# A change to a kernel

A Trainium2 kernel in raw Bass. Each change is traced through the code before it is run; then its result is given, and at the end why.

## The inputs

From the reference program:

~~~python
D_MODEL = 1024
BATCH = 1
SEQ = 512
DEPTH = 2
N_MIXERS = 2
N_SSD_LAYERS = (DEPTH + N_MIXERS - 1) // N_MIXERS
N_LRU_LAYERS = DEPTH // N_MIXERS
SSD_EXPAND = 2
SSD_D_INNER = SSD_EXPAND * D_MODEL
SSD_HEADDIM = 64
SSD_HEADS = SSD_D_INNER // SSD_HEADDIM
SSD_GROUPS = 4
SSD_HPG = SSD_HEADS // SSD_GROUPS
SSD_D_STATE = 128
SSD_CONV = 4
SSD_CHUNK = 128
SSD_CONV_DIM = SSD_D_INNER + 2 * SSD_GROUPS * SSD_D_STATE
SSD_IN_DIM = SSD_D_INNER + SSD_CONV_DIM + SSD_HEADS
LRU_WIDTH = 1280
LRU_HEADS = 10
LRU_BLOCK = LRU_WIDTH // LRU_HEADS
LRU_CONV = 4
LRU_C = 8.0
D_FF = 4 * D_MODEL
FFN_CONV = 3
EPS = 1e-6
N_EVEN = (DEPTH + 1) // 2
N_ODD = DEPTH // 2
HGRN_DIM = D_MODEL // 2
HGRN_HEAD_DIM = 128
HGRN_HEADS = HGRN_DIM // HGRN_HEAD_DIM
HGRN_CHUNK = 64
S5_DIM = D_MODEL - HGRN_DIM
S5_GROUP = 16
S5_GROUPS = S5_DIM // S5_GROUP
S5_STATE = 64
S5_DT_MIN = 1e-3
S5_DT_MAX = 1e-1
EVEN_IN = 4 * HGRN_DIM + S5_DIM
MLA_HEADS = 8
MLA_Q_RANK = 384
MLA_KV_RANK = 256
def setup_inputs(seed=0):
    out = dict(first_inputs(seed))
    for name, value in second_inputs(seed + 1).items():
        if name != "x":
            out[name + "_2"] = value
    return out
def setup_inputs(seed=0):
    import zlib
    import numpy as np
    out = dict(_drawn_inputs(seed))
    spreads = {}
    factors = {'ssd_conv_b': 3.292,
     'lru_b_gx': 8.0,
     'lru_b_ga': 8.0,
     'lru_b_out': 3.267,
     'ffn_conv_b': 3.815,
     'norm_mix_g_2': 6.161,
     'norm_ffn_g_2': 5.36,
     'final_norm_g_2': 8.309,
     'hgrn_lb_logits_2': 3.295,
     'hgrn_norm_g_2': 8.0,
     's5_a_re_2': 64.0,
     's5_a_im_2': 64.0,
     's5_log_dt_2': 64.0,
     's5_b_re_2': 64.0,
     's5_b_im_2': 64.0,
     's5_c_re_2': 64.0,
     's5_c_im_2': 64.0,
     's5_b_glu_2': 46.584,
     'mla_q_norm_g_2': 8.0,
     'mla_kv_norm_g_2': 8.0,
     'ffn_conv_b_2': 7.817}
    for name, (base, spread) in spreads.items():
        noise = np.random.default_rng([zlib.crc32(name.encode()), seed]).standard_normal(out[name].shape)
        drawn = base * np.exp(spread * noise) if base else spread * noise
        out[name] = __import__('jax').numpy.asarray(drawn.astype(out[name].dtype))
    for name, factor in factors.items():
        out[name] = (out[name] * factor).astype(out[name].dtype)
    return out
~~~

## The kernel

This version passes the check below. Parts that the changes do not touch are left out, as marked.

~~~python
import math
from contextlib import ExitStack
import numpy as np
import concourse.bass as bass
from concourse import mybir
from concourse.alu_op_type import AluOpType as ALU
ACT = mybir.ActivationFunctionType
F32 = mybir.dt.float32
F32R = mybir.dt.float32r
I32 = mybir.dt.int32
AX = mybir.AxisListType
P = 128
T = 512
D = 1024
KD = D // P
# ... lines 16 to 30 left out
RING = 5
# ... lines 32 to 64 left out
UNITS = _n
# ... lines 66 to 90 left out
def wait(eng, sem, value):
    if not isinstance(value, int) or value > 0:
        eng.wait_ge(sem, value)
class Chain:
    def __init__(self, eng, sem, n=0):
        self.eng, self.sem, self.n = eng, sem, n
    def __call__(self, ins):
        ins.then_inc(self.sem, 1)
        self.n += 1
        return self.n
    def sync(self):
        self.eng.wait_ge(self.sem, self.n)
# ... lines 103 to 106 left out
def build_program(nc, dram, out_dram):
    ctx = ExitStack()
    with ctx:
# ... lines 110 to 119 left out
        BIG, M_, H_ = place["big"], place["m"], place["h"]
# ... lines 121 to 128 left out
        eps = at("eps", place["eps"], [P, 1])
        xT = at("xT", place["x"], [P, KD, T])
        h_hi = at("h_hi", H_, [P, KD, T], F32R)
        h_lo = at("h_lo", H_ + 16 * KB, [P, KD, T], F32R)
        mT = at("mT", M_, [P, KD, T])
# ... lines 134 to 136 left out
        SCR = BIG + 76 * KB
        sqb = at("sqb", SCR, [P, 2, T])
        ntmp = at("ntmp", SCR + 4 * KB, [P, 2, T])
        rms = at("rms", SCR + 8 * KB, [P, T])
        inv = at("inv", SCR + 10 * KB, [P, T])
        nacc = at("nacc", place["nacc"], [P, T])
        ipre = at("ipre", place["ipre"], [P, T])
# ... lines 144 to 228 left out
        stat = at("stat", SCR + 8 * KB, [P, 4, 32])
        bank = [ctx.enter_context(nc.psum_tensor(f"bank{b}", [P, T], F32)) for b in range(8)]
        def sem(name):
            return ctx.enter_context(nc.semaphore(name))
        w_in = [sem(f"w_in{s}") for s in range(RING)]
        hi_done = sem("hi_done")
        split_done = sem("split_done")
        done = sem("done")
        bank_free = [sem(f"bank_free{b}") for b in range(6)]
        c_in, c_rest = sem("c_in"), sem("c_rest")
        x_in = [sem(f"x_in{k}") for k in range(0, KD, 2)]
        consts = sem("consts")
# ... lines 241 to 247 stand in the diff
            act = nc.scalar
            if u >= UNITS:
                return
            s = u % RING
            w(act, w_in[s], 16 * (u // RING + 1))
            if u >= RING:
                w(act, done, UNIT_END[u - RING])
            act.activation(whi[:, s, 0:WIDTH[u]], raw[:, s, 0:WIDTH[u]], ACT.Copy).then_inc(hi_done, 1)
        class Stage:
            def __init__(self, name, ks, q, p):
                self.name, self.ks, self.q, self.p = name, ks, q, p
                self.u0, self.part0 = UNIT0[name], PART0[name]
# ... lines 260 to 263 left out
            def split_ahead(self, k):
                split_hi(self.u0 + k + RING)
            def unit_ready(self, eng, k):
                w(eng, done, UNIT_END[self.u0 + k])
# ... lines 268 to 322 left out
        stage = {name: Stage(name, KS.get(name, (8,)), q, p) for name, _, q, p in TILES}
        def col(name, k=0, n=1):
            c = COL[name] + k
            if isinstance(c, int):
                return cols[:, c:c + n]
            return cols[:, bass.ds(c, n)]
        class Norm:
            count = dict(sq=0, rms=0, t=0, hi=0)
            def __init__(self, K, src, gain, n, mode, hi=None, lo=None, squared=None):
                c = Norm.count
                self.squared = squared or src
                self.K, self.src, self.gain, self.n, self.mode = K, src, gain, n, mode
                self.hi, self.lo = hi, lo
                self.sq0, self.r0, self.t0, self.h0 = c["sq"], c["rms"], c["t"], c["hi"]
                c["sq"] += K
                c["rms"] += 1
                c["t"] += K
                if mode == "split":
                    c["hi"] += K
            def act(self, act, ready):
                for k in range(self.K):
                    ready(act, k)
                    w(act, n_mm, self.sq0 + k - 1)
                    act.activation(sqb[:, (self.sq0 + k) % 2, :], self.squared(k), ACT.Square).then_inc(n_sq, 1)
                w(act, n_mm, self.sq0 + self.K)
                w(act, n_inv, self.r0)
                act.activation(rms[:], bank[7][:], ACT.Sqrt, bias=eps[:], scale=1.0 / self.n).then_inc(n_rms, 1)
                if self.mode == "split":
                    for k in range(self.K):
                        w(act, n_t, self.t0 + k + 1)
                        act.activation(self.hi(k), ntmp[:, (self.t0 + k) % 2, :], ACT.Copy).then_inc(n_hi, 1)
# ... lines 354 to 358 left out
            def dve(self, dve):
                w(dve, n_rms, self.r0 + 1)
                w(dve, n_t, self.t0)
                dve.reciprocal(inv[:], rms[:]).then_inc(n_inv, 1)
                w(dve, n_inv, self.r0 + 1)
                def low(k):
                    w(dve, n_hi, self.h0 + k + 1)
                    dve.tensor_tensor(self.lo(k), ntmp[:, (self.t0 + k) % 2, :], self.hi(k).bitcast(F32),
                                      ALU.subtract).then_inc(n_lo, 1)
                for k in range(self.K):
# ... lines 369 to 373 left out
                    dst = self.src(k) if self.mode == "final" else ntmp[:, b, :]
# ... lines 375 to 378 left out
                if self.mode == "split":
                    low(self.K - 1)
            def lo_ready(self, pe, k):
                w(pe, n_lo, self.h0 + k + 1)
        def in_x(k):
            return xT[:, k, :]
        def in_m(k):
            return mT[:, k, :]
        def out_h(k):
            return h_hi[:, k, :]
        def out_hl(k):
            return h_lo[:, k, :]
        def rhs_h(kt):
            return h_hi[:, kt, :], h_lo[:, kt, :]
        class Stat:
            count = 0
            def __init__(self):
                self.i = Stat.count
                Stat.count += 1
            def square(self, act, k, src):
                if k == 0:
                    w(act, s_acc, 6 * self.i)
                elif k == 1:
                    w(act, s_mm, self.i)
# ... lines 403 to 412 stand in the diff
                    w(pool, s_mm, self.i)
                    pool.tensor_tensor(nacc[:], sqb[:, 0, :], sqb[:, 1, :], ALU.add).then_inc(s_acc, 1)
                else:
                    pool.wait_ge(s_acc, 6 * self.i + j)
                    pool.tensor_tensor(nacc[:], nacc[:], sqb[:, (j + 1) % 2, :], ALU.add).then_inc(s_acc, 1)
            def pe(self, pe):
                pe.wait_ge(s_acc, 6 * self.i + 6)
                w(pe, s_rms, self.i)
# ... lines 421 to 429 stand in the diff
            count = 0
            def __init__(self, gain):
# ... lines 432 to 492 stand in the diff
        class FFN:
            count = 0, 0
            def __init__(self, f, pairs, kind, prm, pre_norm):
                self.f, self.pairs, self.kind, self.prm, self.norm = f, pairs, kind, prm, pre_norm
                self.up = [stage[f"f{f}_up{a}"] for a in range(2)]
                self.dn = [stage[f"f{f}_dn{a}"] for a in range(2)]
                self.u, self.tap, self.c1, self.cv, self.prod, self.hi = ffn_sems
                self.taps = 2 if kind == "gelu" else 1
                self.p0, self.v0 = FFN.count
                self.prev = [0, pairs[0]]
                FFN.count = self.p0 + sum(pairs), self.v0 + sum(pairs) * self.taps
                self.per = 4 * self.taps
            def prm_col(self, j, c):
                return col(self.prm, j * self.per + c)
            def pe(self, pe):
                for a in range(2):
                    up, dn = self.up[a], self.dn[a]
# ... lines 510 to 513 left out
                    for t in range(KD):
                        dn.pe_tile(pe, t, lambda kt: (act_hi[:, kt, :], act_lo[:, kt, :]),
                                   (lambda kt: up.freed(pe, 2 * kt + 1)) if t == 0 else None)
            def act(self, act, down=None):
                func = ACT.Gelu_apprx_tanh if self.kind == "gelu" else ACT.Silu
                for a in range(2):
                    up, dn, prev = self.up[a], self.dn[a], self.prev[a]
                    for j in range(self.pairs[a]):
                        e, n = j % 2, self.v0 + (j + prev) * self.taps
                        i = self.p0 + j + prev
                        bg, bv = up.bank(2 * j), up.bank(2 * j + 1)
                        act.wait_ge(self.u, i * 2 + 1)
                        act.activation(bg[:], tg[:, e, :], ACT.Identity, bias=self.prm_col(j + prev, 3),
                                       scale=self.prm_col(j + prev, 2)).then_inc(self.tap, 1)
                        up.split_ahead(2 * j)
                        act.wait_ge(self.cv, n + 1)
                        act.activation(tg[:, e, :], bg[:], func).then_inc(up.free(2 * j), 1)
                        if self.taps == 2:
                            act.wait_ge(self.u, i * 2 + 2)
                            act.activation(bv[:], tv[:, e, :], ACT.Identity, bias=self.prm_col(j + prev, 7),
                                           scale=self.prm_col(j + prev, 6)).then_inc(self.tap, 1)
                        up.split_ahead(2 * j + 1)
                        act.wait_ge(self.prod, i + 1)
                        act.activation(act_hi[:, j, :], bv[:], ACT.Copy).then_inc(self.hi, 1)
                    if a == 0 or down is None:
                        for k in range(16):
                            dn.split_ahead(k)
                    else:
                        down(act, dn)
            def dve(self, dve, after=None):
                for a in range(2):
                    up, dn, prev = self.up[a], self.dn[a], self.prev[a]
                    def low(j):
                        dve.wait_ge(self.hi, self.p0 + j + prev + 1)
                        dve.tensor_tensor(act_lo[:, j, :], up.bank(2 * j + 1)[:], act_hi[:, j, :].bitcast(F32),
                                          ALU.subtract).then_inc(up.free(2 * j + 1), 1)
# ... lines 550 to 561 left out
                    for j in range(self.pairs[a]):
# ... lines 563 to 565 left out
                        dve.tensor_tensor(tg[:, e, :], bg[:], ipre[:], ALU.mult).then_inc(self.u, 1)
                        if j:
                            low(j - 1)
                        conv(bg, tg[:, e, :], j, 0)
                        up.tile_ready(dve, 2 * j + 1)
                        dve.tensor_tensor(tv[:, e, :] if self.taps == 2 else bv[:], bv[:], ipre[:],
# ... lines 572 to 579 left out
                    low(self.pairs[a] - 1)
                    onto_x = self.kind != "gelu"
                    for t in range(KD):
                        dn.tile_ready(dve, t)
                        dst = (xT if onto_x else mT)[:, t, :]
                        if onto_x or a == 1:
                            dve.tensor_tensor(dst, dn.bank(t)[:], dst, ALU.add).then_inc(dn.free(t), 1)
                        else:
# ... lines 588 to 619 stand in the diff
                stat.pool(pool, j)
            return lows(u, st.u0 + KD + RING)
        def residual_pre_dve(dve, st, pre):
            for t in range(KD):
                st.tile_ready(dve, t)
                dve.tensor_tensor(xT[:, t, :], xT[:, t, :], st.bank(t)[:], ALU.add).then_inc(st.free(t), 1)
            pre.dve(dve)
        s_u, s_tap, s_c1 = sem("conv_u"), sem("conv_tap"), sem("conv_c")
        dt_act, dt_dve = sem("dt_act"), sem("dt_dve")
        act_own, dve_own = sem("act_own"), sem("dve_own")
        tr_nat, tr_et, nat_ok, et_ok = sem("tr_nat"), sem("tr_et"), sem("nat_ok"), sem("et_ok")
        tr_x, xdt_ok, z_scaled, z_tanh = sem("tr_x"), sem("xdt_ok"), sem("z_scaled"), sem("z_tanh")
        g_cb, g_bt, g_cbm, g_bn, g_xdd, g_ds, g_ent = (
            sem("g_" + s) for s in ("cb", "bt", "cbm", "bn", "xdd", "ds", "ent"))
        p_cs, p_sub, p_min, p_ec, p_E, p_S, p_Cd, p_y, p_ev, p_g = (
            sem("p_" + s) for s in ("cs", "sub", "min", "ec", "E", "S", "Cd", "y", "ev", "g"))
        norm0 = pre("mix_pre", 0)
        gnorms = [Norm(4, (lambda k, g=g: xbc[:, 4 * g + k, :]), (lambda k, g=g: col("ssd_norm", 4 * g + k)), 512, "split",
                       (lambda k, g=g: g_hi[:, 4 * g + k, :]), (lambda k, g=g: g_lo[:, 4 * g + k, :]))
                  for g in range(SSD_G)]
        post0 = post("mix_post", 0)
# ... lines 641 to 742 left out
        def ssd_act(act, own):
            stage["ssd_dt"].split_ahead(0)
            act.wait_ge(dt_dve, 1)
            act.activation(dd[:, 0, :], dd[:, 0, :], ACT.Identity, bias=col("dt_bias")[0:32, :]).then_inc(dt_act, 1)
            act.wait_ge(dt_act, 1)
            own.link(act.activation(dd[:, 1, :], dd[:, 0, :], ACT.Abs))
            act.activation(dd[:, 1, :], dd[:, 1, :], ACT.Exp, scale=-1.0).then_inc(dt_act, 1)
            act.activation(acol[:, 0:1], col("a_log")[0:32, :], ACT.Exp).then_inc(dt_act, 1)
            act.wait_ge(dt_dve, 2)
            act.activation(dd[:, 3, :], dd[:, 2, :], ACT.Ln).then_inc(dt_act, 1)
# ... lines 753 to 756 left out
            for t in range(24):
                act.wait_ge(s_u, t + 1)
                act.activation(st.bank(t)[:], ctap[:, t % 2, :], ACT.Identity, bias=col("ssd_conv", t * 5 + 4),
                               scale=col("ssd_conv", t * 5 + 3)).then_inc(s_tap, 1)
# ... lines 761 to 765 left out
            act.activation(dd[:, 1, :], dd[:, 1, :], ACT.Exp).then_inc(dt_act, 1)
            act.wait_ge(tr_et, 1)
            act.activation(etot[:].rearrange("p a b -> p (a b)"), bank[5][:, 0:P], ACT.Exp).then_inc(et_ok, 1)
            zt = stage["ssd_z"]
            def z_tanh_of(i):
                act.wait_ge(z_scaled, i + 1)
                w(act, p_g, i)
                act.activation(zr[:], zt.bank(i)[:], ACT.Tanh, scale=0.5).then_inc(z_tanh, 1)
                zt.split_ahead(i)
            for g in range(SSD_G):
                for q in range(4):
                    i = 4 * g + q
                    for e in range(2):
# ... lines 779 to 782 left out
                        act.activation(ec[:, e, :], bank[4 + e][:], ACT.Exp).then_inc(p_ec, 1)
                        act.wait_ge(p_min, h + 1)
                        act.activation(t1[:, e, :], t1[:, e, :], ACT.Exp).then_inc(p_E, 1)
                    if q:
                        z_tanh_of(i - 1)
                z_tanh_of(4 * g + 3)
# ... lines 789 to 796 stand in the diff
            norm0.stat.inverse_ready(dve)
            st.tile_ready(dve, 0)
            dve.tensor_tensor(x, st.bank(0)[0:32, :], ipre[0:32, :], ALU.mult).then_inc(st.free(0), 1)
            st.freed(dve, 0)
            dve.engine_nop().then_inc(dt_dve, 1)
            dve.wait_ge(dt_act, 2)
# ... lines 803 to 805 left out
            own.link(dve.reciprocal(v, v))
# ... lines 807 to 821 left out
            dve.tensor_tensor(dd[:, 1, :].rearrange("p (c l) -> p c l", c=NC), tot.broadcast_to((32, NC, P)), cs3,
                              ALU.subtract).then_inc(dt_dve, 1)
# ... lines 824 to 826 left out
            for t in range(24):
                b = st.bank(t)
                st.tile_ready(dve, t)
                dve.tensor_tensor(ctap[:, t % 2, :], b[:], ipre[:], ALU.mult).then_inc(s_u, 1)
# ... lines 831 to 849 left out
            def z_scale(i):
                zt.tile_ready(dve, i)
                dve.tensor_tensor(zt.bank(i)[:], zt.bank(i)[:], ipre[:], ALU.mult).then_inc(z_scaled, 1)
# ... lines 853 to 864 left out
            for g in range(SSD_G):
# ... lines 866 to 890 left out
                for q in range(4):
# ... lines 892 to 894 left out
                    for e in range(2):
# ... lines 896 to 898 left out
                        dve.tensor_tensor(t1[:, e, :].rearrange("p (c l) -> p c l", c=NC),
                                          bank[4 + e][:].rearrange("p (c l) -> p c l", c=NC),
                                          nat[:, 0, :, h:h + 1].broadcast_to((P, NC, P)), ALU.subtract).then_inc(p_sub, 1)
# ... lines 902 to 916 left out
            for g in range(SSD_G):
                gnorms[g].dve(dve)
            so = stage["ssd_out"]
            for t in range(KD):
                so.tile_ready(dve, t)
                dve.tensor_copy(mT[:, t, :], so.bank(t)[:]).then_inc(so.free(t), 1)
# ... lines 923 to 934 stand in the diff
            def rhs(kt):
                return hi[:, kt, :], lo[:, kt, :]
            pe_first(pe, [(st, 0), (st, 1)], rhs, ready)
            for t in range(2, KD):
                st.pe_tile(pe, t, rhs)
        def lru_pe(pe):
            st = stage["lru_in"]
            norm1.pe_first(pe, [(st, t) for t in range(3)])
# ... lines 943 to 945 left out
            for t in range(2 * NL):
                h, u = t // 2, t // 4
                st.pe_start(pe, t)
                s, b = (st.u0 + u) % RING, t % 4
                if b == 0:
                    pe.wait_ge(split_done, st.u0 + u + 1)
# ... lines 952 to 957 left out
            out_pe(pe, stage["lru_out"], lo_hi, lo_lo, lambda kt: pe.wait_ge(l_pl, kt + 1))
            post1.stat.pe(pe)
        def lru_act(act, own):
            lam = col("lru_lam", 0, NL)
            own.link(act.activation(lam8[:, 0, :], lam, ACT.Abs))
            act.activation(lam8[:, 1, :], lam8[:, 0, :], ACT.Exp, scale=-1.0).then_inc(l_lam, 1)
            act.wait_ge(l_lam, 2)
            act.activation(lam8[:, 3, :], lam8[:, 2, :], ACT.Ln).then_inc(l_lam, 1)
            st = stage["lru_in"]
            for t in range(2 * NL):
                act.wait_ge(l_u, t + 1)
                b = st.bank(t)[:]
                if t < NL:
                    act.activation(ybr[:, t, :], b, ACT.Gelu_apprx_tanh, bias=col("lru_by", t)).then_inc(st.free(t), 1)
                else:
                    j = t - NL
                    w(act, l_x, j - 1)
                    act.activation(ltap[:, j % 2, :], b, ACT.Identity, bias=col("lru_bx", j)).then_inc(st.free(t), 1)
                    if j >= 2:
                        act.wait_ge(l_x, j - 1)
                        act.activation(xb_hi[:, j - 2, :], xbr[:, j - 2, :], ACT.Copy).then_inc(l_hi, 1)
                st.split_ahead(t)
            for j in (NL - 2, NL - 1):
                act.wait_ge(l_x, j + 1)
                act.activation(xb_hi[:, j, :], xbr[:, j, :], ACT.Copy).then_inc(l_hi, 1)
            st = stage["lru_gate"]
            for t in range(2 * NL):
                h = t // 2
                st.tile_ready(act, t)
                dst, bias = (gx, "lru_bgx") if t % 2 == 0 else (ga, "lru_bga")
                act.activation(dst[:, h, :], st.bank(t)[:], ACT.Sigmoid, bias=col(bias, h)).then_inc(st.free(t), 1)
                if t % 4 == 3:
                    st.split_ahead(t // 4)
            act.wait_ge(l_lam, 4)
            for k in range(NL):
                own.link(act.activation(lth[:, k, :], ga[:, k, :], ACT.Tanh, scale=lam8[:, 1, k:k + 1]))
                own.link(act.activation(ga[:, k, :], ga[:, k, :], ACT.Exp, scale=lam8[:, 0, k:k + 1]))
                act.activation(lh[:, k, :], ga[:, k, :], ACT.Square).then_inc(l_a, 1)
            for k in range(NL):
                act.wait_ge(l_q, k + 1)
                act.activation(lth[:, k, :], lth[:, k, :], ACT.Sqrt).then_inc(l_s, 1)
                if k >= 1:
                    act.wait_ge(l_h, k)
# ... lines 1001 to 1008 stand in the diff
            dve.wait_ge(l_lam, 1)
            dve.tensor_scalar(v, u, 1.0, None, ALU.add).then_inc(l_lam, 1)
            dve.wait_ge(l_lam, 3)
            own.link(dve.tensor_scalar(v, v, -1.0, 1e-30, ALU.add, ALU.max))
            own.link(dve.reciprocal(v, v))
            own.link(dve.tensor_tensor(ln, ln, u, ALU.mult))
# ... lines 1015 to 1018 left out
            own.link(dve.scalar_tensor_tensor(out=v, in0=lam, scalar=0.0, in1=ln, op0=ALU.min, op1=ALU.subtract))
# ... lines 1020 to 1022 left out
            norm1.stat.inverse_ready(dve)
            def conv(j):
                st.freed(dve, NL + j)
                src, cv = ltap[:, j % 2, :], xbr[:, j, :]
                own.link(dve.tensor_scalar(cv, src, col("lru_conv", 5 * j + 3), col("lru_conv", 5 * j + 4), ALU.mult,
# ... lines 1028 to 1036 left out
            def low_x(j):
                dve.wait_ge(l_hi, j + 1)
                dve.tensor_tensor(xb_lo[:, j, :], xbr[:, j, :], xb_hi[:, j, :].bitcast(F32), ALU.subtract).then_inc(l_lo, 1)
            for t in range(2 * NL):
                b = st.bank(t)[:]
                st.tile_ready(dve, t)
                dve.tensor_tensor(b, b, ipre[:], ALU.mult).then_inc(l_u, 1)
# ... lines 1044 to 1058 left out
            for k in range(NL):
# ... lines 1060 to 1065 left out
                if k >= 1:
                    dve.wait_ge(l_ph, k)
                    dve.tensor_tensor(lo_lo[:, k - 1, :], lh[:, k - 1, :], lo_hi[:, k - 1, :].bitcast(F32),
                                      ALU.subtract).then_inc(l_pl, 1)
            dve.wait_ge(l_ph, NL)
            dve.tensor_tensor(lo_lo[:, NL - 1, :], lh[:, NL - 1, :], lo_hi[:, NL - 1, :].bitcast(F32),
                              ALU.subtract).then_inc(l_pl, 1)
            so = stage["lru_out"]
            for t in range(KD):
                so.tile_ready(dve, t)
                dve.tensor_scalar(mT[:, t, :], so.bank(t)[:], col("lru_bout", t), None, ALU.add).then_inc(so.free(t), 1)
        e_u, e_lb, e_f, e_ln, e_b, e_eb, e_q, e_enb, e_kd, e_d, e_k2e, e_k2 = (
            sem("e_" + s) for s in ("scaled", "lb", "f", "ln", "b", "eb", "q", "enb", "kd", "d", "k2e", "k2"))
        e_tr, e_vn, e_at, e_am, e_ds, e_st, e_o, e_og = (sem("e_" + s) for s in ("tr", "vn", "at", "am", "ds", "st", "o", "og"))
        v_in, v_prm, v_exp, v_bb, v_ca, v_tr, v_wb, v_k0p, v_k0 = (
            sem("v_" + s) for s in ("in", "prm", "exp", "bb", "ca", "tr", "wb", "k0p", "k0"))
        v_bu, v_mm, v_v, v_ct, v_v0, v_w, v_om, v_s, v_y = (
# ... lines 1083 to 1089 stand in the diff
        ffn_pre2 = pre("ffn_g2", 0)
        ffn2 = FFN(2, (12, 10), "silu", "ffn2_0", ffn_pre2)
        norm3 = pre("mix_g2", 1)
        def even_pe(pe):
            st = stage["ev_in"]
            norm2.pe_first(pe, [(st, t) for t in range(3)])
            for t in range(3, 20):
# ... lines 1097 to 1205 left out
            for t in range(8):
                ready = (lambda kt: w(pe, n_lo, hnorm[kt].h0 + 1) if kt < 4 else w(pe, u_olo, kt - 3)) if t == 0 else None
# ... lines 1208 to 1210 left out
        def even_act(act, own):
            st = stage["ev_in"]
            act.wait_ge(e_lb, 1)
            act.activation(lbv[:, 0:2, :], lbv[:, 0:2, :], ACT.Exp).then_inc(e_lb, 1)
            act.activation(s5c[:, 0, :], col("s5_logdt", 0, S5T), ACT.Exp).then_inc(v_exp, 1)
            for t in range(20):
# ... lines 1217 to 1220 left out
                if t == 11:
                    for h in range(HG):
                        act.wait_ge(e_f, h + 1)
                        act.activation(bcum[:, h, :], bcum[:, h, :], ACT.Ln).then_inc(e_ln, 1)
                if t == 15:
                    for h in range(HG):
                        act.wait_ge(e_b, h + 1)
                        act.activation(kd[:, h, :], bcum[:, h, :], ACT.Exp).then_inc(e_eb, 1)
                        own(act.activation(dec[:, h, :], bcum[:, h, 63:T:64], ACT.Exp))
                        act.wait_ge(e_d, h + 1)
                        act.activation(k2[:, h, :], k2[:, h, :], ACT.Exp).then_inc(e_k2e, 1)
                        act.wait_ge(e_q, h + 1)
                        act.activation(kd[:, h, :], bcum[:, h, :], ACT.Exp, scale=-1.0).then_inc(e_enb, 1)
                if t == 3:
                    act.wait_ge(v_prm, 1)
                    act.activation(s5c[:, 4, :], s5c[:, 2, :], ACT.Exp).then_inc(v_exp, 1)
# ... lines 1237 to 1243 left out
            for c in range(2):
                act.activation(wb[:, 0, c].rearrange("p a b -> p (a b)"), bank[4 + c][:], ACT.Copy).then_inc(v_wb, 1)
            for j in range(4):
                act.wait_ge(u_y, 2 * j + 2)
                own.link(act.activation(zf[:, j, :], zf[:, j, :], ACT.Gelu_apprx_tanh))
                act.activation(z_hi[:, j, :], zf[:, j, :], ACT.Copy).then_inc(u_hi, 1)
            st = stage["glu"]
            def out_high(t):
                act.wait_ge(u_o, t + 1)
                act.activation(h_hi[:, 4 + t, :], zf[:, t, :], ACT.Copy).then_inc(u_ohi, 1)
            for t in range(4):
                st.tile_ready(act, t)
                w(act, u_o, t - 1)
                act.activation(otmp[:, t % 2, :], st.bank(t)[:], ACT.Sigmoid, bias=col("b_glu", t)).then_inc(st.free(t), 1)
# ... lines 1258 to 1263 left out
        def even_dve(dve, own):
# ... lines 1265 to 1269 left out
            dve.tensor_tensor(lbv[:, 1, :], l1, lbv[:, 2, :], ALU.subtract).then_inc(e_lb, 1)
# ... lines 1271 to 1279 left out
            def scale(t):
                st.tile_ready(dve, t)
                b = st.bank(t)[:]
                if t // 4 in (1, 4):
                    dve.tensor_tensor(b, b, ipre[:], ALU.mult).then_inc(e_u, 1)
                else:
                    dve.tensor_tensor(ev[:, t, :], b, ipre[:], ALU.mult).then_inc(st.free(t), 1)
# ... lines 1287 to 1301 left out
            for h in range(HG):
# ... lines 1303 to 1308 left out
                dve.tensor_tensor(k2[:, h, :].rearrange("p (c l) -> p c l", l=64), b3[:, :, 63:64].broadcast_to((P, 8, 64)),
                                  b3, ALU.subtract).then_inc(e_d, 1)
# ... lines 1311 to 1327 left out
            def head_states(h):
# ... lines 1329 to 1337 left out
                for n in range(7):
                    src = chunk(bank[n % 2], n // 2)
# ... lines 1340 to 1381 left out
            def s5_body(m):
                first = m == 0
                for r in range(4):
                    u, b = m * 4 + r, r % 2
                    src = bank[4 + r][:].rearrange("p (c j l) -> p c j l", c=2, j=4)
# ... lines 1387 to 1532 left out
        a_s, a_m, a_p, a_n, a_t, a_pt, a_o, a_oh, a_ol = (
            sem("a_" + s) for s in ("s", "m", "p", "n", "t", "pt", "o", "oh", "ol"))
# ... lines 1535 to 1539 left out
        ffn3 = FFN(3, (12, 10), "silu", "ffn2_1", ffn_pre3)
        final = Stat()
        x_out = sem("x_out")
        SCALE = 192.0 ** -0.5
        NA = MLA_H * NC
        def small_stage_pe(pe, st, tiles, per_unit, kts, operands, ready):
            for t in range(tiles):
# ... lines 1547 to 1549 left out
                if j == 0:
                    pe.wait_ge(split_done, st.u0 + u + 1)
# ... lines 1552 to 1560 left out
        def small_stage_act(act, st, tiles, per_unit, dst, before=None):
            for t in range(tiles):
# ... lines 1563 to 1565 left out
                act.activation(dst(t), st.bank(t)[:], ACT.Copy).then_inc(st.free(t), 1)
# ... lines 1567 to 1628 left out
        def mla_act(act, own):
# ... lines 1630 to 1643 left out
            def high(h):
                act.wait_ge(a_o, NC * h + NC)
                act.activation(h_hi[:, h, :], bank[h % 2][:], ACT.Copy).then_inc(a_oh, 1)
            for n in range(NA + 2):
                if n < NA:
# ... lines 1649 to 1651 left out
                    act.activation(prb[:, n % 2, 0:L], bank[2 + n % 4][:, 0:L], ACT.Exp, bias=stat[:, 1, n:n + 1],
                                   scale=SCALE, accum_out=stat[:, 2, n:n + 1]).then_inc(a_p, 1)
                if 1 <= n <= NA:
# ... lines 1655 to 1657 left out
                    act.activation(prt[:, (n - 1) % 2, 0:L], bank[6 + (n - 1) % 2][:, 0:L], ACT.Copy).then_inc(a_pt, 1)
# ... lines 1659 to 1661 left out
        def mla_dve(dve, own):
# ... lines 1663 to 1670 left out
            def scale(t):
                st.tile_ready(dve, t)
                dve.tensor_tensor(od[:, t, :], st.bank(t)[:], ipre[:], ALU.mult).then_inc(st.free(t), 1)
# ... lines 1674 to 1712 left out
            def low(h):
                dve.wait_ge(a_oh, h + 1)
                dve.tensor_tensor(h_lo[:, h, :], bank[h % 2][:], h_hi[:, h, :].bitcast(F32), ALU.subtract).then_inc(a_ol, 1)
# ... lines 1716 to 1730 left out
        def _(sp):
            def load(name, k):
                u = UNIT0[name] + k
                if u >= RING:
                    sp.wait_ge(done, UNIT_END[u - RING])
                sp.dma_start(raw[:, u % RING, 0:WIDTH[u]], dram[name][k]).then_inc(w_in[u % RING], 16)
# ... lines 1737 to 1746 left out
            for k in range(KD):
                sp.wait_ge(x_out, k + 1)
                sp.dma_start(out_dram[:, k, :], xT[:, k, :]).then_inc(out_sem, 16)
            sp.wait_ge(out_sem, 16 * KD)
        @block_ctx.gpsimd
        def _(pool):
# ... lines 1753 to 1758 left out
            pool.memset(eps[:], EPS).then_inc(consts, 1)
# ... lines 1760 to 1772 left out
            pool.wait_ge(consts, 12)
            def lows(first, end):
                for u in range(first, end):
                    s, n = u % RING, WIDTH[u]
                    pool.wait_ge(hi_done, u + 1)
                    pool.tensor_tensor(wlo[:, s, 0:n], raw[:, s, 0:n], whi[:, s, 0:n].bitcast(F32), ALU.subtract)\
# ... lines 1779 to 1792 stand in the diff
                if j in (1, 3):
                    u = lows(u, u + 1)
            u = squares(u, stage["ssd_out"], post0.stat, ffn_pre0.stat)
            u = squares(u, ffn0.dn[1], ffn_post0.stat, norm1.stat)
            u = squares(u, stage["lru_out"], post1.stat, ffn_pre1.stat)
            u = squares(u, ffn1.dn[1], ffn_post1.stat, norm2.stat)
            u = lows(u, UNIT0["glu"] + RING)
            s5_pool(pool)
            u = residual_squares(pool, u, stage["ev_out"], ffn_pre2.stat, lows)
            u = squares(u, ffn2.dn[1], norm3.stat)
            u = residual_squares(pool, u, stage["od_out"], ffn_pre3.stat, lows)
            squares(u, ffn3.dn[1], final)
        @block_ctx.tensor
        def _(pe):
            ssd_pe(pe)
            ffn0.pe(pe)
            ffn_post0.stat.pe(pe)
            lru_pe(pe)
            ffn1.pe(pe)
            ffn_post1.stat.pe(pe)
# ... lines 1813 to 1815 left out
            ffn3.pe(pe)
            final.pe(pe)
        @block_ctx.scalar
        def _(act):
            own = Chain(act, act_own)
            for k in range(KD // 2):
                act.dma_start(xT[:, 2 * k:2 * k + 2, :], dram["x"][:, 2 * k:2 * k + 2, :]).then_inc(x_in[k], 16)
            act.wait_ge(c_in, 16)
            for k in range(KD):
                if k < RING:
# ... lines 1826 to 1844 stand in the diff
                    for q in range(dn.q):
                        if t < KD - 1:
# ... lines 1847 to 1859 stand in the diff
            norm0.dve(dve)
            dve.wait_ge(consts, 12)
            dve.wait_ge(c_rest, 16)
            ssd_dve(dve, own)
            post_pre_dve(dve, post0, ffn_pre0)
            ffn0.dve(dve)
            post_pre_dve(dve, ffn_post0, norm1)
            lru_dve(dve, own)
            post_pre_dve(dve, post1, ffn_pre1)
            ffn1.dve(dve)
            post_pre_dve(dve, ffn_post1, norm2)
# ... lines 1871 to 1880 stand in the diff
                                         op0=ALU.mult, op1=ALU.mult).then_inc(x_out, 1)
def _pack(wt, ks):
    K, N = wt.shape
    a, n, q = ks[0], N // P, len(ks)
    t = wt.reshape(q, a, P, n, P).transpose(3, 0, 2, 1, 4)
    return np.ascontiguousarray(t.reshape(n * q, P, a * P))
# ... lines 1887 to 1895 left out
def _layout(a):
# ... lines 1897 to 1901 left out
    seg["ssd_out"] = _pack(a["ssd_w_out"][0], (8, 8))
# ... lines 1903 to 1979 left out
~~~

## The check

Each version is built for the chip and then run in the instruction-level simulator with its race detector on. The run must end, and the outputs must be finite and agree with the reference within bounds. A version can fail by a data race, a semaphore race, a deadlock, NaN or inf, wrong values, a read of memory that it has not written, or a refusal by the build. The simulator fills memory that was never written with NaN and refuses most reads of bytes that still belong to an earlier tile.

## Change 1, to the kernel above

~~~diff
--- before.py
+++ after.py
@@ -241,7 +241,7 @@
         out_sem = sem("out_sem")
         n_sq, n_mm, n_rms, n_inv, n_t, n_hi, n_lo = (sem("n_" + s) for s in ("sq", "mm", "rms", "inv", "t", "hi", "lo"))
         s_sq, s_acc, s_mm, s_rms, s_inv = (sem("s_" + s) for s in ("sq", "acc", "mm", "rms", "inv"))
-        p_hg, p_hi, p_lo, b_t, x_new = (sem("p_" + s) for s in ("hg", "high", "low", "t", "x"))
+        p_hi, p_lo, b_t, x_new = (sem("p_" + s) for s in ("high", "low", "t", "x"))
         def w(eng, s, v):
             wait(eng, s, v)
         def split_hi(u):
@@ -403,10 +403,12 @@
                 else:
                     w(act, s_acc, 6 * self.i + max(k - 2, 1))
                 act.activation(sqb[:, k % 2, :], src, ACT.Square).then_inc(s_sq, 1)
-            def root(self, act):
+            def root(self, act, dst):
                 act.wait_ge(s_mm, self.i + 1)
                 w(act, s_inv, self.i)
-                act.activation(rms[:], bank[7][:], ACT.Sqrt, bias=eps[:], scale=1.0 / D).then_inc(s_rms, 1)
+                act.activation(rms[:], bank[7][:], ACT.Ln, bias=eps[:], scale=1.0 / D).then_inc(s_rms, 1)
+                act.wait_ge(s_rms, self.i + 1)
+                act.activation(dst, rms[:], ACT.Exp, scale=-0.5).then_inc(s_inv, 1)
             def pool(self, pool, j):
                 pool.wait_ge(s_sq, 8 * self.i + j + 2)
                 if j == 0:
@@ -421,9 +423,6 @@
                 pe.matmul(bank[7][:], ones[:], nacc[:], start=True, stop=False)
                 pe.wait_ge(s_sq, 8 * self.i + 8)
                 pe.matmul(bank[7][:], ones[:], sqb[:, 1, :], start=False, stop=True).then_inc(s_mm, 1)
-            def invert(self, dve, dst):
-                dve.wait_ge(s_rms, self.i + 1)
-                dve.reciprocal(dst, rms[:]).then_inc(s_inv, 1)
             def inverse_ready(self, eng):
                 eng.wait_ge(s_inv, self.i + 1)
         class Post:
@@ -432,61 +431,59 @@
                 self.gain, self.stat = gain, Stat()
                 self.x0 = KD * Post.count
                 Post.count += 1
+            def new_x(self, k):
+                return bank[3 + k % 3][:]
             def dve_tile(self, dve, k):
-                b = bank[4 + k % 2]
-                dve.scalar_tensor_tensor(out=b[:], in0=mT[:, k, :], scalar=self.gain(k), in1=bank[6][:],
+                b = self.new_x(k)
+                dve.scalar_tensor_tensor(out=b, in0=mT[:, k, :], scalar=self.gain(k), in1=bank[6][:],
                                          op0=ALU.mult, op1=ALU.mult).then_inc(b_t, 1)
                 dve.wait_ge(b_t, self.x0 + k + 1)
-                dve.tensor_tensor(xT[:, k, :], b[:], xT[:, k, :], ALU.add).then_inc(x_new, 1)
+                dve.tensor_tensor(b, b, xT[:, k, :], ALU.add).then_inc(x_new, 1)
             def x_ready(self, eng, k):
                 eng.wait_ge(x_new, self.x0 + k + 1)
         class Pre:
             count = 0
-            def __init__(self, gain):
-                self.gain, self.stat = gain, Stat()
+            def __init__(self, gain, post=None):
+                self.gain, self.stat, self.post = gain, Stat(), post
                 self.h0 = KD * Pre.count
                 Pre.count += 1
-            def act_gain(self, act, k):
-                w(act, p_lo, self.h0 + k - 1)
-                act.activation(bank[4 + k % 2][:], xT[:, k, :], ACT.Copy, scale=self.gain(k)).then_inc(p_hg, 1)
-            def act_split(self, act, k):
-                act.wait_ge(p_hg, self.h0 + k + 1)
-                act.activation(h_hi[:, k, :], bank[4 + k % 2][:], ACT.Copy).then_inc(p_hi, 1)
+            def x(self, k):
+                return self.post.new_x(k) if self.post else xT[:, k, :]
             def act_high(self, act, k):
-                self.act_gain(act, k)
-                self.stat.square(act, k, xT[:, k, :])
-                self.act_split(act, k)
+                act.activation(h_hi[:, k, :], self.x(k), ACT.Copy, scale=self.gain(k)).then_inc(p_hi, 1)
             def dve_low(self, dve, k):
                 dve.wait_ge(p_hi, self.h0 + k + 1)
-                dve.tensor_tensor(h_lo[:, k, :], bank[4 + k % 2][:], h_hi[:, k, :].bitcast(F32),
-                                  ALU.subtract).then_inc(p_lo, 1)
+                dve.scalar_tensor_tensor(out=h_lo[:, k, :], in0=self.x(k), scalar=self.gain(k),
+                                         in1=h_hi[:, k, :].bitcast(F32), op0=ALU.mult, op1=ALU.subtract).then_inc(p_lo, 1)
             def lo_ready(self, pe, k):
                 pe.wait_ge(p_lo, self.h0 + k + 1)
-            def act(self, act, ready):
+            def act(self, act, last):
                 for k in range(KD):
-                    ready(act, k)
+                    self.post.x_ready(act, k)
                     self.act_high(act, k)
-                self.stat.root(act)
+                    act.activation(xT[:, k, :], self.x(k), ACT.Copy)
+                    self.stat.square(act, k, self.x(k))
+                    if k == 3:
+                        last.split_ahead(KD * last.q - 1)
+                self.stat.root(act, ipre[:])
             def dve(self, dve):
                 for k in range(KD):
                     self.dve_low(dve, k)
-                self.stat.invert(dve, ipre[:])
             def pe_first(self, pe, tiles):
                 pe_first(pe, tiles, rhs_h, lambda kt: self.lo_ready(pe, kt))
                 self.stat.pe(pe)
         def post_pre_dve(dve, post, pre):
-            post.stat.invert(dve, bank[6][:])
             post.stat.inverse_ready(dve)
             for k in range(KD):
-                if k >= 2:
-                    dve.wait_ge(p_lo, pre.h0 + k - 1)
+                if k >= 3:
+                    dve.wait_ge(s_sq, KD * pre.stat.i + k - 2)
+                    dve.wait_ge(p_lo, pre.h0 + k - 2)
                 post.dve_tile(dve, k)
                 if k:
                     pre.dve_low(dve, k - 1)
             pre.dve_low(dve, KD - 1)
-            pre.stat.invert(dve, ipre[:])
-        def pre(name, layer):
-            return Pre(lambda k: col(name, layer * KD + k))
+        def pre(name, layer, post=None):
+            return Pre(lambda k: col(name, layer * KD + k), post)
         def post(name, layer):
             return Post(lambda k: col(name, layer * KD + k))
         ffn_sems = [sem("f_" + s) for s in ("scaled", "tap", "c1", "conv", "prod", "hi")]
@@ -588,32 +585,29 @@
                             dve.tensor_copy(dst, dn.bank(t)[:]).then_inc(dn.free(t), 1)
                         if a == 1 and after is not None:
                             after(t)
-        def squares_behind(act, st, stat, src):
+        def squares_behind(act, st, stat, src, dst):
             for t in range(KD):
                 for q in range(st.q):
-                    if t == KD - 1 and q == st.q - 1:
-                        break
-                    st.split_ahead(t * st.q + q)
+                    if t < KD - 1 or q < st.q - 1:
+                        st.split_ahead(t * st.q + q)
+                if t == KD - 1:
+                    act.activation(rms[:, 0:1], eps[:], ACT.Ln)
                 st.freed(act, t)
                 stat.square(act, t, src(t))
-            st.split_ahead(KD * st.q - 1)
+            stat.root(act, dst)
         def residual_pre_act(act, st, pre):
             for t in range(KD - 1):
                 st.split_ahead(t)
                 st.freed(act, t)
                 pre.stat.square(act, t, xT[:, t, :])
-            pre.act_gain(act, 0)
-            pre.act_gain(act, 1)
             st.tile_ready(act, KD - 1)
-            pre.act_split(act, 0)
-            pre.act_split(act, 1)
+            for k in range(KD - 1):
+                pre.act_high(act, k)
             st.freed(act, KD - 1)
+            pre.act_high(act, KD - 1)
             pre.stat.square(act, KD - 1, xT[:, KD - 1, :])
-            for k in range(2, KD):
-                pre.act_gain(act, k)
-                pre.act_split(act, k)
             st.split_ahead(KD - 1)
-            pre.stat.root(act)
+            pre.stat.root(act, ipre[:])
         def residual_squares(pool, u, st, stat, lows):
             for j in range(6):
                 u = lows(u, st.u0 + min(j + 2, KD - 1) + RING)
@@ -789,8 +783,7 @@
             act.wait_ge(p_g, NX)
             for g in range(SSD_G):
                 gnorms[g].act(act, lambda a, k: None)
-            squares_behind(act, stage["ssd_out"], post0.stat, in_m)
-            post0.stat.root(act)
+            squares_behind(act, stage["ssd_out"], post0.stat, in_m, bank[6][:])
         def ssd_dve(dve, own):
             x, u, v, ln = (dd[:, n, :] for n in range(4))
             st = stage["ssd_dt"]
@@ -923,12 +916,12 @@
         l_u, l_x, l_c, l_hi, l_lo = (sem("l_" + s) for s in ("scaled", "x", "c", "hi", "lo"))
         l_lam, l_a, l_q, l_s, l_h, l_ph, l_pl = (
             sem("l_" + s) for s in ("lam", "a", "q", "s", "h", "prod_hi", "prod_lo"))
-        ffn_pre0 = pre("ffn_pre", 0)
+        ffn_pre0 = pre("ffn_pre", 0, post0)
         ffn0 = FFN(0, (16, 16), "gelu", "ffn1_0", ffn_pre0)
         ffn_post0 = post("ffn_post", 0)
-        norm1 = pre("mix_pre", 1)
+        norm1 = pre("mix_pre", 1, ffn_post0)
         post1 = post("mix_post", 1)
-        ffn_pre1 = pre("ffn_pre", 1)
+        ffn_pre1 = pre("ffn_pre", 1, post1)
         ffn1 = FFN(1, (16, 16), "gelu", "ffn1_1", ffn_pre1)
         ffn_post1 = post("ffn_post", 1)
         def out_pe(pe, st, hi, lo, ready):
@@ -1001,8 +994,7 @@
                     act.activation(lo_hi[:, k - 1, :], lh[:, k - 1, :], ACT.Copy).then_inc(l_ph, 1)
             act.wait_ge(l_h, NL)
             act.activation(lo_hi[:, NL - 1, :], lh[:, NL - 1, :], ACT.Copy).then_inc(l_ph, 1)
-            squares_behind(act, stage["lru_out"], post1.stat, in_m)
-            post1.stat.root(act)
+            squares_behind(act, stage["lru_out"], post1.stat, in_m, bank[6][:])
         def lru_dve(dve, own):
             lam = col("lru_lam", 0, NL)
             v0, u, v, ln = (lam8[:, n, :] for n in range(4))
@@ -1083,7 +1075,7 @@
             sem("v_" + s) for s in ("bu", "mm", "v", "ct", "v0", "w", "om", "s", "y"))
         pool_own = sem("pool_own")
         u_y, u_z, u_hi, u_lo, u_sg, u_o, u_ohi, u_olo = (sem("u_" + s) for s in ("y", "z", "hi", "lo", "sg", "o", "ohi", "olo"))
-        norm2 = pre("mix_g2", 0)
+        norm2 = pre("mix_g2", 0, ffn_post1)
         hnorm = [Norm(1, (lambda k, h=h: otmp[:, h % 2, :]), (lambda k, h=h: col("hgrn_g", h)), P, "split",
                       (lambda k, h=h: h_hi[:, h, :]), (lambda k, h=h: h_lo[:, h, :]),
                       squared=(lambda k, h=h: bank[2 + h % 2][:])) for h in range(HG)]
@@ -1779,14 +1771,18 @@
                         .then_inc(split_done, 1)
                 return end
             def squares(u, st, *stats):
+                end = min(st.u0 + st.q * KD + RING, UNITS)
                 for j in range(6):
-                    u = lows(u, min(st.u0 + st.q * (j + 2) + RING, UNITS))
+                    u = lows(u, min(st.u0 + st.q * (j + 2) + RING, end - 1))
                     stats[0].pool(pool, j)
-                u = lows(u, min(st.u0 + st.q * KD + RING, UNITS))
+                u = lows(u, end - 1)
                 for stat in stats[1:]:
-                    for j in range(6):
+                    for j in range(3):
                         stat.pool(pool, j)
-                return u
+                    u = lows(u, end)
+                    for j in range(3, 6):
+                        stat.pool(pool, j)
+                return lows(u, end)
             u = lows(0, 3)
             for j in range(6):
                 norm0.stat.pool(pool, j)
@@ -1826,19 +1822,18 @@
                     split_hi(k)
                 act.wait_ge(x_in[k // 2], 16)
                 norm0.act_high(act, k)
+                norm0.stat.square(act, k, xT[:, k, :])
             act.wait_ge(consts, 12)
             act.wait_ge(c_rest, 16)
-            norm0.stat.root(act)
+            norm0.stat.root(act, ipre[:])
             ssd_act(act, own)
-            ffn_pre0.act(act, post0.x_ready)
-            ffn0.act(act, lambda act, dn: squares_behind(act, dn, ffn_post0.stat, in_m))
-            ffn_post0.stat.root(act)
-            norm1.act(act, ffn_post0.x_ready)
+            ffn_pre0.act(act, stage["ssd_out"])
+            ffn0.act(act, lambda act, dn: squares_behind(act, dn, ffn_post0.stat, in_m, bank[6][:]))
+            norm1.act(act, ffn0.dn[1])
             lru_act(act, own)
-            ffn_pre1.act(act, post1.x_ready)
-            ffn1.act(act, lambda act, dn: squares_behind(act, dn, ffn_post1.stat, in_m))
-            ffn_post1.stat.root(act)
-            norm2.act(act, ffn_post1.x_ready)
+            ffn_pre1.act(act, stage["lru_out"])
+            ffn1.act(act, lambda act, dn: squares_behind(act, dn, ffn_post1.stat, in_m, bank[6][:]))
+            norm2.act(act, ffn1.dn[1])
             even_act(act, own)
             def next_h(act, dn):
                 for t in range(KD):
@@ -1847,13 +1842,13 @@
                             dn.split_ahead(t * dn.q + q)
                     dn.freed(act, t)
                     norm3.act_high(act, t)
+                    norm3.stat.square(act, t, xT[:, t, :])
                 for q in range(dn.q):
                     dn.split_ahead((KD - 1) * dn.q + q)
             ffn2.act(act, next_h)
-            norm3.stat.root(act)
+            norm3.stat.root(act, ipre[:])
             mla_act(act, own)
-            ffn3.act(act, lambda act, dn: squares_behind(act, dn, final, in_x))
-            final.root(act)
+            ffn3.act(act, lambda act, dn: squares_behind(act, dn, final, in_x, bank[6][:]))
         @block_ctx.vector
         def _(dve):
             own = Chain(dve, dve_own)
@@ -1871,10 +1866,8 @@
             even_dve(dve, own)
             ffn2.dve(dve, lambda t: norm3.dve_low(dve, t - 1) if t else None)
             norm3.dve_low(dve, KD - 1)
-            norm3.stat.invert(dve, ipre[:])
             mla_dve(dve, own)
             ffn3.dve(dve)
-            final.invert(dve, bank[6][:])
             final.inverse_ready(dve)
             for k in range(KD):
                 dve.scalar_tensor_tensor(out=xT[:, k, :], in0=xT[:, k, :], scalar=col("final_g", k), in1=bank[6][:],
~~~

### Trace

1. Hunks in order.
- Semaphores: `p_hg` is dropped.
- `Stat.root` takes `dst`; Sqrt becomes Ln (`s_rms`), a wait, then Exp (`s_inv`) into `ipre` or `bank[6]`.
- `Stat.invert` (DVE) is removed.
- `Post.new_x` is `bank[3 + k % 3]`; the sum stays in the bank. `Pre.act_high` and `dve_low` read `self.x(k)` with the gain; `Pre.act` copies bank to `xT`, squares from the bank, and calls `split_ahead` at k = 3. `post_pre_dve` waits at k >= 3 on `s_sq` and `p_lo`.
- `squares_behind` adds a one-column Ln into `rms[:, 0:1]`, calls `root`, and loses its last `split_ahead`. `residual_pre_act` uses `act_high`.
- Call sites pass `bank[6][:]` or `ipre[:]`; four `Pre` objects receive a `post`.
- Pool `squares` holds back unit `end - 1`.
- The scalar block adds explicit squares for `norm0` and `norm3`; the vector block drops its `invert` calls.

2. Arithmetic of `root`. Exp(-0.5 · Ln(sum/D + eps)) equals the former reciprocal of the root. The argument is at least 1e-6, so Ln is finite. `s_rms` and `s_inv` still rise once per `Stat`. The read of `rms` by Exp is ordered by `act.wait_ge(s_rms, self.i + 1)`. The next full write of `rms` is behind `w(act, s_inv, self.i)`. ScalarE may write fp32 into PSUM, so `dst = bank[6][:]` is legal, and DVE reads it after `inverse_ready`.

3. Is the added `act.activation(rms[:, 0:1], eps[:], ACT.Ln)` ordered against the full write of `rms` that follows? The sequence on ACT at t = 7 is:
- the small Ln, which has no `then_inc`;
- `st.freed(act, 7)`;
- in `square`, `w(act, s_acc, 6i + 5)` and the Square, which increments `s_sq` to 8i + 8;
- in `root`, `act.wait_ge(s_mm, i + 1)`, then the full Ln.

PE increments `s_mm` only after `pe.wait_ge(s_sq, 8 * self.i + 8)`. The full Ln therefore follows the completion of the Square issued after the small Ln. The Trainium skill, "PSUM — Partial Sum Buffer", states that the ScalarE queue is strict FIFO and that an update attached to an instruction fires on its completion. On that basis the later Square's increment covers the small Ln, and the overwrite is ordered. Earlier readers of `rms` are the previous Exp on ACT (awaited through `inverse_ready` by DVE, whose `free(t)` ACT has since awaited) and, for `post0`, the `gnorms` reciprocal, which precedes `n_t`, awaited in `Norm.act`. `final` follows MLA, where `stat` shares `SCR + 8 * KB` with `rms`; the whole of `ffn3` with its waits lies between. `eps` is written by the pool's memset and awaited through `consts`.

4. Bank rotation in `post_pre_dve`. Banks run 3, 4, 5, 3, 4, 5, 3, 4 for k = 0..7. On DVE, trip k writes b (`b_t`), waits, adds `xT[:, k]` in place (`x_new`), then runs `dve_low(k - 1)`. At k = 3 it waits `s_sq >= 8i + 1` (Square 0, the last ACT reader of bank 3) and `p_lo >= h0 + 1` (`dve_low(0)`, issued at trip 1). At k = 7 it waits `8i + 5` and `h0 + 5`, tile 4, bank 4. Reuse of each bank is closed by these two waits. Whether PE's stages touch banks 3 to 5 meanwhile depends on `Stage.bank` and `pe_first`, which are left out.

5. Who reads `new_x(k)` after `x_new`? ACT, in `Pre.act`, after `x_ready`, issues three reads of the same bank in turn:
- `act_high`, which increments `p_hi` to h0 + k + 1;
- `act.activation(xT[:, k, :], self.x(k), ACT.Copy)`;
- the Square of `self.x(k)`.

DVE's `dve_low(k)` waits only `dve.wait_ge(p_hi, self.h0 + k + 1)` and then reads `in0=self.x(k)`, the same bank on all 128 partitions. `p_hi` fires after the first of ACT's three reads. Is the DVE read kept apart from the second and third? At k = 0, `dve_low(0)` is issued in trip 1 after `dve_tile(1)`, with no `s_sq` wait, since that wait starts at k >= 3. At k = 3, `dve_low(3)` sits in trip 4, whose wait is `s_sq >= 8i + 2`, covering tile 1 only. At k = 7, `pre.dve_low(dve, KD - 1)` follows the loop with the last wait at `8i + 5`. ACT's copy and Square wait for nothing from `p_lo`. No line separates them. DVE does two operations per tile before it waits on `p_hi`. The Trainium skill, "PSUM — Partial Sum Buffer", states that two engines on one bank and quadrant collide even when both only read, with wrong data and an error status. In the earlier code the split copy was ACT's last access to the bank before `p_hi`, and the Square read `xT` in SBUF. This is a new bank conflict, first at `ffn_pre0`, bank 3, and again on each tile of four norms.

6. The copy into `xT[:, k]` has no increment. DVE's read of old `xT[:, k]` precedes `x_new`, which ACT awaits. The next reader comes after `inverse_ready` on the Exp later in ACT's queue, covered in the same FIFO sense as step 3.

7. Is the delayed unit a deadlock? Let end = u0 + 8q + 5. ACT now splits unit end − 1 at k = 3 of `Pre.act`, after Square 3 (`s_sq` = 8i + 4). The pool runs `lows` to end − 1 exclusive, then j = 0..2 of the second stat, needing `s_sq` up to 8i + 4, then the held unit, then j = 3..5. Square 3 needs `s_acc >= 6i + 1`, Square 4 needs `6i + 2`; both come before the pool stalls on `hi_done`. `split_hi` waits for `done` of the stage's last unit, already finished. The cycle does not close. For `final` the last units are at or past `UNITS` only if `ffn3.dn[1]` is the last stage; then `split_hi` returns for them, unit `UNITS - 1` was split earlier, and `lows(u, end)` finishes it. `squares(u, ffn2.dn[1], norm3.stat)` has one stat; its clamp only defers unit end − 1 to the return, and `next_h` splits it after Square 7. No hang there.

8. Norms without a `post`. `self.x(k)` is `xT`, in SBUF; ACT and DVE only read it. In `residual_pre_act`, `h_hi` writes follow `st.tile_ready(act, KD - 1)`, so PE has finished reading `h_hi`; tiles 0..6 were `freed` in the loop, tile 7 just before its use. `ipre` is now written by ACT after `s_mm`, which follows Squares that depend on DVE work later than its last `ipre` read. An F32R output of Copy with a pointer scale takes legal SBUF operands; the Trainium skill does not say how its rounding is modelled, and `h_lo` subtracts the stored value in any case.

9. Weighing. Counts, values and the pool's order hold. The small Ln and the copy into `xT` lack their own increments and rest on queue order, a lesser risk of the same kind. Step 5 is unordered on every schedule: ACT and DVE read one PSUM bank with no wait between them, first at tile 0 of `ffn_pre0`. The expected first failure is that bank conflict, provided the detector treats read against read on a bank as the hardware does.

Verdict before the run: it fails with a data race (chance of passing: 42 in 100).

### Result

The version failed with a data race.

~~~text
PsumBankConflict: PSUM bank conflict (core 0): DVE READ(bank3) and the earlier Activation READ(bank3) both use PSUM bank 3, partitions 0-31, and nothing orders them: the earlier instruction is Activation instruction #268 and engine DVE is only synchronized with Activation instructions through #266.
Prior Instruction I-17509 : ACT Activation wait:S[s_acc]>=12 out=[dt.float32@sqb_63_set:[[1024, 128], [1, 512]]] in=[dt.float32@bank3_set:[[512, 128], [1, 512]], 0, 1, 0] func=ActivationFunctionType.Square  update:S[s_sq]++1
Current Instruction I-21580 : DVE TensorScalarPtr wait:S[p_high]>=9 out=[dt.float32r@h_lo_58_set:[[4096, 128], [1, 512]]] in=[dt.float32@bank3_set:[[512, 128], [1, 512]], dt.float32@cols_49_set+32:[[1128, 128], [1, 1]], dt.float32@h_hi_57_set:[[4096, 128], [1, 512]]] op0=AluOpType.mult reverse0=False op1=AluOpType.subtract reverse1=False apply_transpose=False is_tensor_scalar_addr=False is_scalar_tensor_tensor=True is_tensor_tensor_scan=False negate_second_output=False  update:S[p_low]++1
~~~

## Trying a fix

Step 5 found this: Activation #268 is the Square of bank 3, while DVE's `dve_low(0)`, waiting only for `p_high` >= 9, is synchronized through #266, the `act_high`. The repair must make `p_hi` follow all three ACT reads; placing `act_high` last does so without another wait.

~~~diff
--- before.py
+++ after.py
@@ -461,7 +461,7 @@
                 for k in range(KD):
                     self.post.x_ready(act, k)
-                    self.act_high(act, k)
                     act.activation(xT[:, k, :], self.x(k), ACT.Copy)
                     self.stat.square(act, k, self.x(k))
+                    self.act_high(act, k)
                     if k == 3:
                         last.split_ahead(KD * last.q - 1)
~~~

`p_hi` now completes after the copy and Square, so both `dve_low` and PE's later bank reuse through `p_lo` follow every ACT read. Bank rotation still waits for `p_lo`, which covers the moved `act_high`. Square can delay `p_hi` until pool progress, but the pool's held unit is split at k = 3 without needing new PE work. The left-out bank mapping and the small Ln's ordering remain risks, yet a pass is more likely. Chance of passing: 77 in 100.

The patched version passed the check.

The run confirms that `p_hi` on ACT's last bank read ends the conflict; the patched version was not run on a chip. The patch cures the fault: the overlap of `dve_low(k)` with ACT's copy and Square of tile k, which it takes away, was the fault itself. "The repair must make `p_hi` follow all three ACT reads" is too strong: the copy and Square could instead wait for `p_lo`. The separate `s_sq` wait in `post_pre_dve` is now implied by its `p_lo` wait.

## Why change 1 failed

The deciding rule is in the Trainium skill, "PSUM — Partial Sum Buffer": two engines on one bank and quadrant collide even when both only read, with status 1004 and mostly wrong data. A chip would be harmed whenever the reads overlap (not run). Before the change, the instruction incrementing `p_hi` was ACT's last access to that tile's bank, and the Square read `xT` in SBUF.

The trace in hindsight. The forecast before the first run was right, and step 5 decided it. Step 2 is too broad in one sentence: after `norm0` the next full write of `rms` is the Sqrt of `gnorms` in `Norm.act`, which does not wait on `s_inv`; `act.wait_ge(dt_dve, 1)` in `ssd_act`, which DVE raises after `norm0.stat.inverse_ready(dve)`, orders it instead. In step 5 the wait `s_sq >= 8i + 2` covers tiles 0 and 1, not tile 1 only; the finding there stands. The message settles step 9's doubt: the detector counts read against read. Step 4 left PE's use of banks 3 to 5 to left-out lines; step 7's case for `final` holds only if `ffn3.dn[1]` is the last stage, which no printed line shows; step 3's cover for the `gnorms` reciprocal leaned on the unprinted `n_t` increment. The small Ln and the `xT` copy, which step 9 calls a lesser risk, still have no increments of their own in the patched version; they rest on queue order and on the increments of later ACT instructions, as steps 3 and 6 argue, and the checker accepted them.

To carry over. When a value moves from SBUF into a PSUM bank that ACT and DVE both read, list each engine's accesses to that bank, quadrant by quadrant, and check that the increment releasing the second engine comes with the first engine's last access or with a later compute instruction or drain of that engine, or that the first engine's later accesses wait for the second engine. Two reads need ordering there as much as a write does.
